# A change to a kernel

A Trainium2 kernel in raw Bass. Each change is traced through the code before it is run; then its result is given, and at the end why.

## The inputs

From the reference program:

~~~python
D_MODEL = 1024
BATCH = 1
SEQ = 256
DEPTH = 2
N_EVEN = (DEPTH + 1) // 2
N_ODD = DEPTH // 2
DN_ALPHA = (2.0 * DEPTH) ** 0.25
DN_BETA = (8.0 * DEPTH) ** -0.25
LN_EPS = 1e-5
NEG = -1e30
Q_BLOCK = 128
GM_WIDTH = D_MODEL // 2
GM_GROUPS = 4
GM_GROUP_DIM = GM_WIDTH // GM_GROUPS
GM_CHUNK = 128
MLA_HEADS = 8
MLA_NOPE = 64
MLA_ROPE = 32
MLA_V = 64
MLA_Q_RANK = D_MODEL // 4
MLA_KV_RANK = D_MODEL // 8
ROPE_BASE = 10000.0
AB_IN = 2 * GM_WIDTH + MLA_Q_RANK + MLA_KV_RANK + MLA_ROPE
AB_MIX = GM_WIDTH + MLA_HEADS * MLA_V
AB_SPLITS = (GM_WIDTH, 2 * GM_WIDTH, 2 * GM_WIDTH + MLA_Q_RANK,
             2 * GM_WIDTH + MLA_Q_RANK + MLA_KV_RANK)
NSA_HEADS = 16
NSA_GROUPS = 2
NSA_HPG = NSA_HEADS // NSA_GROUPS
NSA_DH = 64
NSA_CMP_LEN = 32
NSA_CMP_STRIDE = 16
NSA_CMP_HIDDEN = 256
NSA_SEL_LEN = 64
NSA_TOPK = 8
NSA_SEL_QBLOCK = 64
NSA_WINDOW = 512
NSA_BRANCHES = 3
NSA_KV = NSA_GROUPS * NSA_DH
C_MIX = NSA_HEADS * NSA_DH
NSA_FORCE = 1e4
MOE_GROUPS = 4
def setup_inputs(seed=0):
    out = dict(first_inputs(seed))
    for name, value in second_inputs(seed + 1).items():
        if name != "x":
            out[name + "_2"] = value
    return out
def setup_inputs(seed=0):
    import zlib
    import numpy as np
    out = dict(_drawn_inputs(seed))
    spreads = {}
    factors = {'ab_gm_ln_b': 7.038,
     'ab_mla_q_norm': 5.566,
     'ab_mla_kv_norm': 3.625,
     'c_cmp_pos': 3.972,
     'c_gate_b': 5.108,
     'moe_b_rg': 5.027,
     'moe_b_re': 5.488,
     'norm_mix_2': 7.652,
     'norm_ffn_2': 3.483,
     'attn_q_norm_2': 8.0,
     'attn_k_norm_2': 8.0,
     'moe_b_rg_2': 7.678,
     'moe_b_re_2': 6.547,
     'final_norm_2': 2.834}
    for name, (base, spread) in spreads.items():
        noise = np.random.default_rng([zlib.crc32(name.encode()), seed]).standard_normal(out[name].shape)
        drawn = base * np.exp(spread * noise) if base else spread * noise
        out[name] = __import__('jax').numpy.asarray(drawn.astype(out[name].dtype))
    for name, factor in factors.items():
        out[name] = (out[name] * factor).astype(out[name].dtype)
    return out
~~~

## The kernel

This version passes the check below. Parts that the changes do not touch are left out, as marked.

~~~python
from contextlib import ExitStack
import numpy as np
import concourse.bass as bass
from concourse import mybir
F32 = mybir.dt.float32
I32 = mybir.dt.int32
ALU = mybir.AluOpType
ACT = mybir.ActivationFunctionType
AX = mybir.AxisListType
P = 128
D = 1024
TOK = 256
TT = TOK // P
KC = D // P
NEG = -1e30
RING = 6
# ... lines 17 to 21 left out
SIDE = P // CAP
# ... lines 23 to 28 left out
FN1, FN2 = D // 4, D // 2
ALPHA = (2.0 * 2) ** 0.25
LN_EPS, RMS_EPS = 1e-5, 1e-6
CONSTS = 9
class Phase:
    def __init__(self, kind, layer, fn=0):
        self.kind, self.layer, self.fn = kind, layer, fn
        self.slot0 = 0
        self.moe = 0
        self.xt = 0
        self.h = 0
        self.ln = 0
# ... lines 41 to 45 left out
def moe_slots(fn):
    return (2 * D * fn * SIDE + fn * D * SIDE) // (P * SLOT)
def build_model(nc, a, out, plan):
    with ExitStack() as ctx:
        def sb(name, shape, dt=F32):
            return ctx.enter_context(nc.sbuf_tensor(name, shape, dt))
        def sem(name):
            return ctx.enter_context(nc.semaphore(name))
        ring = sb("ring", [P, RING, SLOT])
        X = sb("X", [P, TT, D])
        XT = sb("XT", [P, KC, TOK])
        HM = sb("HM", [P, TT, D])
        gain = sb("gain", [P, D])
        shift = sb("shift", [P, D])
# ... lines 60 to 66 stand in the diff
        ones = sb("ones", [P, P])
        zeros = sb("zeros", [P, P])
        before = sb("before", [P, P])
        causal = sb("causal", [P, P])
        iota = sb("iota", [P, CAP])
        iota_i = sb("iota_i", [P, CAP], I32)
        thresh = sb("thresh", [P, MAXPASS - 1])
        stat = sb("stat", [P, 64])
        half = sb("half", [P, 64])
        extra_f = sb("extra_f", [P, 4])
        extra_i = sb("extra_i", [1, 4, 2], I32)
        acc = ctx.enter_context(nc.psum_tensor("acc", [P, TT, D], F32))
        pa = ctx.enter_context(nc.psum_tensor("pa", [P, 2, 512], F32))
        pb = ctx.enter_context(nc.psum_tensor("pb", [P, 2, 512], F32))
# ... lines 81 to 94 left out
        ln_used = sem("ln_used")
# ... lines 96 to 98 left out
        small = sem("small_loaded")
        out_done = sem("out_done")
        phase_done = sem("phase_done")
# ... lines 102 to 115 left out
        def slot_fill(sp, q, parts):
            if q >= RING:
                sp.wait_ge(freed, q - RING + 1)
            for dst, src in parts:
                sp.dma_start(dst, src).then_inc(full[q % RING], 16)
        def bc(v, shape):
            return v.to_broadcast(shape)
# ... lines 123 to 125 left out
            def take(self, *shape, rows=P):
                n = 1
                for s in shape:
                    n *= s
                v = self.t[0:rows, self.at:self.at + n]
                self.at += n
                assert self.at <= self.t.shape[1], (self.at, self.t.shape)
                if len(shape) == 1:
                    return v
                names = " ".join(f"d{i}" for i in range(len(shape)))
                return v.rearrange(f"p ({names}) -> p {names}", **{f"d{i}": s for i, s in enumerate(shape) if i})
# ... lines 137 to 140 left out
        def input_wait(eng, ph, t=TT - 1):
# ... lines 142 to 146 left out
        def transpose_tensor(pe, src, ph=None):
            for t in range(TT):
                if ph:
                    input_wait(pe, ph, t)
                dst = by_chunk((pa, pb)[t])
# ... lines 152 to 154 left out
        def transpose_scalar(act, n, dst):
            act.wait_ge(xt_ps, 2 * n + 1)
            nc.scalar.copy(dst[:, :, 0:P], by_chunk(pa)).then_inc(xt_ready, 1)
        def transpose_vector(dve, n, dst):
            dve.wait_ge(xt_ps, 2 * n + 2)
            nc.vector.tensor_copy(dst[:, :, P:TOK], by_chunk(pb)).then_inc(xt_ready, 1)
        def gain_pool(pool, n, g, b=None):
            if n:
                pool.wait_ge(ln_used, n)
            if b is None:
                pool.dma_start(gain[:, :], g.partition_broadcast(P)).then_inc(ln_loaded, 32)
                return
            pool.dma_start(gain[:, :], g.partition_broadcast(P)).then_inc(ln_loaded, 16)
            pool.dma_start(shift[:, :], b.partition_broadcast(P)).then_inc(ln_loaded, 16)
# ... lines 169 to 175 left out
        def pow_pool(pool, cols, eps=None):
            n = served.next()
            pool.wait_ge(var_ready, n)
            x = stat[:, cols]
            if eps is not None:
                nc.gpsimd.tensor_scalar(x, x, eps, None, ALU.add).then_inc(eps_added, 1)
                pool.wait_ge(eps_added, n)
# ... lines 183 to 190 stand in the diff
        def ln_vector(dve, ph, link, mixed=False):
            dve.wait_ge(ln_loaded, 32 * (ph.ln + 1))
            v = nc.vector
            for t in range(TT):
# ... lines 195 to 197 left out
                st, mv = stat[:, 12 * t:12 * t + 12], stat[:, 24 + 2 * t:26 + 2 * t]
                link(v.scalar_tensor_tensor(x, x, ALPHA, acc[:, t, :], ALU.mult, ALU.add))
# ... lines 200 to 203 left out
                v.tensor_scalar(stat[:, 32 + t:33 + t], mv[:, 1:2], LN_EPS, None, ALU.add).then_inc(var_ready, 1)
                link(v.scalar_tensor_tensor(x, x, mv[:, 0:1], gain[:, :], ALU.subtract, ALU.mult))
                rstd_wait(dve)
                v.scalar_tensor_tensor(x, x, stat[:, 32 + t:33 + t], shift[:, :], ALU.mult, ALU.add).then_inc(h_ready, 1)
                dve.wait_ge(h_ready, TT * ph.lnh + t + 1)
            dve.sem_inc(ln_used, 1)
        junk = work[:, 9200:9200 + D]
        def mod_of(i):
            return mod[:, i * D:(i + 1) * D]
        def square_scalar(act, x, col, to=junk, ready=var_ready):
            nc.scalar.activation(to, x, ACT.Square, scale=float(D) ** -0.5, accum_out=stat[:, col:col + 1]).then_inc(squared, 1)
            act.wait_ge(squared, squares.next())
            act.sem_inc(ready, 1)
        def squares_scalar(act, first, to=junk):
            for t in range(TT):
                act.wait_ge(x_ready, first + t + 1)
                square_scalar(act, X[:, t, :], 32 + t, to)
        def scale_vector(dve, ln, link, which):
            dve.wait_ge(ln_loaded, 32 * (ln + 1))
            link(nc.vector.scalar_tensor_tensor(shift[:, :], mod_of(which + 1), 1.0, gain[:, :], ALU.add, ALU.mult))
        def modulate_vector(dve, link, which, t, h):
            v = nc.vector
            link(v.tensor_tensor(HM[:, t, :], X[:, t, :], shift[:, :], ALU.mult))
            rstd_wait(dve)
            v.scalar_tensor_tensor(HM[:, t, :], HM[:, t, :], stat[:, 32 + t:33 + t], mod_of(which), ALU.mult, ALU.add).then_inc(h_ready, 1)
            dve.wait_ge(h_ready, h)
        def gated_vector(dve, link, which, t, n):
            link(nc.vector.tensor_tensor(HM[:, t, :], acc[:, t, :], mod_of(which)[:, :], ALU.mult))
            nc.vector.tensor_tensor(X[:, t, :], X[:, t, :], HM[:, t, :], ALU.add).then_inc(x_ready, 1)
            dve.wait_ge(x_ready, n)
        def mixed_vector(dve, ph, link):
            nxt = plan[ph.i + 1]
            dve.wait_ge(row_copied, ph.rows0)
            scale_vector(dve, nxt.ln, link, 3)
            for t in range(TT):
                dve.wait_ge(mix_done, TT * ph.mix + t + 1)
                gated_vector(dve, link, 2, t, ph.x0 + t + 1)
                modulate_vector(dve, link, 3, t, TT * (nxt.h - 1) + t + 1)
            dve.sem_inc(ln_used, 1)
        area = Area(work)
        m_xg = XT[:, :, 0:P]
        m_p = area.take(TT, P)
        m_pw = area.take(TT, P)
        m_pwt = area.take(TOK)
        m_silu = area.take(512)
        m_hh = area.take(512)
# ... lines 250 to 271 left out
        def router_pool(pool, ph):
# ... lines 273 to 275 left out
            for lo, hi, n in ((0, NG, "g"), (NG, NG + NE, "e")):
                pool.dma_start(wr[:, :, lo:hi], a[f"moe_w_r{n}{s}"][ph.layer].rearrange("(k p) n -> p k n", p=P)).then_inc(wr_loaded, 16)
                pool.dma_start(br[:, lo:hi], a[f"moe_b_r{n}{s}"][ph.layer].partition_broadcast(P)).then_inc(wr_loaded, 16)
# ... lines 279 to 302 left out
        def router_vector(dve, ph, link):
# ... lines 304 to 317 left out
            v.tensor_tensor(m_g[1], lg, bc(gmax.unsqueeze(2), [P, TT, NG]), ALU.subtract).then_inc(rexp_in, 1)
# ... lines 319 to 347 left out
            dve.sem_inc(extra_ready, 1)
        def round_sync(sp, ph, g, wait_free, fills, slot_of, inc):
# ... lines 350 to 354 left out
            for i in range(n):
                dst = slot_of(i)
                wait_free(i)
                if i < n - n_down:
                    for m, w in enumerate((gate, up)):
                        src = w[ex].rearrange("j (c p r) f -> c p j (r f)", p=P, r=rows)[i]
                        sp.dma_start(dst[:, m * SLOT // 2:(m + 1) * SLOT // 2].rearrange("p (j f) -> p j f", j=SIDE), src).then_inc(fills(i), inc)
                else:
                    for m in range(2):
                        c = i - (n - n_down)
                        src = down[bass.ds(g * SIDE + m * 2, 2), c * P:(c + 1) * P, :].rearrange("j p f -> p j f")
                        sp.dma_start(dst[:, m * SLOT // 2:(m + 1) * SLOT // 2].rearrange("p (j f) -> p j f", j=2), src).then_inc(fills(i), inc)
        def round_tensor(pe, ph, r, t, wait_full, free, slot_of):
            fn = ph.fn
            src = source(ph)
# ... lines 370 to 419 left out
        def round_scalar(act, ph, r, t, freed_up, freed_all):
            fn = ph.fn
            act.wait_ge(r["gathered"], t + 1 + START)
            nc.scalar.copy(m_xg[:, 0:4, :], pa[:, 0, :].rearrange("p (k c) -> p k c", c=P)).then_inc(r["xg_copied"], 1)
            freed_up(act)
            nc.scalar.activation(m_silu[:, 0:fn], pb[:, 0, 0:fn], ACT.Silu).then_inc(r["silu_done"], 1)
            freed_all(act)
            nc.scalar.copy(m_yg[:, 0:4, :], pa[:, 0, :].rearrange("p (k c) -> p k c", c=P)).then_inc(r["y_copied"], 1)
        def round_vector(dve, ph, r, t, g, freed_all):
            fn = ph.fn
# ... lines 430 to 436 left out
            v.tensor_tensor(one, bc(iota[:, :].unsqueeze(1).unsqueeze(1), shape),
                            bc(m_rank[:, :, ex].unsqueeze(3), shape), ALU.is_equal).then_inc(r["p_ready"], 1)
            dve.wait_ge(r["p_ready"], t + 1 + START)
            dve.wait_ge(r["pwt_ps"], t + START)
            v.tensor_tensor(gated, one, bc(m_w[:, :, ex].unsqueeze(3), shape), ALU.mult).then_inc(r["pw_ready"], 1)
            v.tensor_scalar(m_rank[:, :, ex], m_rank[:, :, ex], float(CAP), None, ALU.subtract).then_inc(r["rank_next"], 1)
            dve.wait_ge(r["gathered"], t + 1 + START)
            v.tensor_copy(m_xg[:, 4:8, :], pa[:, 1, :].rearrange("p (k c) -> p k c", c=P)).then_inc(r["xg_copied"], 1)
# ... lines 445 to 447 left out
            v.tensor_tensor(m_hh[:, 0:fn], m_silu[:, 0:fn], pb[:, 1, 0:fn], ALU.mult).then_inc(r["hh_ready"], 1)
            dve.wait_ge(r["ht_ps"], t + 1 + START)
            v.tensor_copy(m_ht[:, 0:fn // P, :], pb[:, 0, 0:fn].rearrange("p (c s) -> p c s", s=P)).then_inc(r["ht_copied"], 1)
            freed_all(dve)
            v.tensor_copy(m_yg[:, 4:8, :], pa[:, 1, :].rearrange("p (k c) -> p k c", c=P)).then_inc(r["y_copied"], 1)
# ... lines 453 to 492 left out
        def moe_other(eng, ph, body, last=False):
# ... lines 494 to 516 left out
        def tables_pool(pool, link):
# ... lines 518 to 520 left out
            g.memset(half[:, :], -0.5).then_inc(consts, 1)
# ... lines 522 to 533 left out
            link(g.tensor_copy(thresh[:, :], iota_i[:, 0:MAXPASS - 1]))
            link(g.tensor_scalar(thresh[:, :], thresh[:, :], 1.0, float(CAP), ALU.add, ALU.mult))
            g.memset(extra_f[:, :], 0.0).then_inc(consts, 1)
        MODC = 6 * D // 512
        CTXC = 2 * D // 512
# ... lines 539 to 545 stand in the diff
        cond_ready, cond_silu = sem("cond_ready"), sem("cond_silu")
        part_copied, row_ps, row_copied, sel_ready = sem("part_copied"), sem("row_ps"), sem("row_copied"), sem("selectors_ready")
        work_free = sem("work_free")
        bias_loaded = sem("bias_loaded")
        rows_moved = [sem(f"rows_moved{i}") for i in range(2)]
        def rows_count(layer, n):
            done = 0
            for l in range(layer + 1):
                for m in range(n % 2, MODC if l < layer else n + 1, 2):
                    done += 32 if l == 0 and m < CTXC else 16
            return done
        def d_part(n, early):
            return work[:, 5120 + n % 2 * 512:5632 + n % 2 * 512] if n >= early else XT[:, 2 * (n % 2):2 * (n % 2) + 2, :].rearrange("p k c -> p (k c)")
        def w_mod_sync(sp, ph, layer):
            w = a["w_mod_2"][layer]
            for n in range(MODC):
                q = ph.slot_mod + n
                dst = ring[:, q % RING, :].rearrange("p (k c) -> p k c", k=KC)
                src = w[:, n * 512:(n + 1) * 512].rearrange("(k p) c -> p k c", p=P)
                slot_fill(sp, q, [(dst[:, 0:4, :], src[:, 0:4, :]), (dst[:, 4:8, :], src[:, 4:8, :])])
        def cond_vector(dve, layer):
# ... lines 567 to 573 stand in the diff
            else:
                pe.wait_ge(part_copied, MODC * layer + n)
            q = ph.slot_mod + n
            slot_wait(pe, q)
            w = ring[:, q % RING, :].rearrange("p (k c) -> p k c", k=KC)
            for r in range(2):
                for j in range(SIDE):
                    k = SIDE * r + j
                    last = nc.tensor.matmul(d_bank[j * CAP:(j + 1) * CAP, :], d_cond[:, k, :], w[:, k, :], start=(r == 0), stop=(r == 1))
            last.then_inc(freed, 1)
        def block_scalar(act, ph, layer, n, early):
            act.wait_ge(freed, ph.slot_mod + n + 1)
            if n >= 2:
                act.wait_ge(rows_moved[n % 2], rows_count(layer, n - 2))
            nc.scalar.copy(d_part(n, early), d_bank).then_inc(part_copied, 1)
        def rows_pool(pool, layer, early):
            if layer:
                pool.wait_ge(row_ps, MODC + CTXC)
            pool.dma_start(mod_rows[64:64 + MODC, :], a["b_mod_2"][layer].rearrange("(n c) -> n c", c=512)).then_inc(bias_loaded, 16)
            for n in range(MODC):
                pool.wait_ge(part_copied, MODC * layer + n + 1)
# ... lines 595 to 603 left out
        def mod_tensor(pe, ph):
            pe.wait_ge(bias_loaded, 16 * (ph.layer + 1))
            for n in (MODC - 2, MODC - 1):
                pe.wait_ge(rows_moved[n % 2], rows_count(ph.layer, n))
            blocks = mod_blocks(ph)
            for i, n in enumerate(blocks):
                if i == 0 or i == N_SHIFT_SCALE:
                    pe.wait_ge(sel_ready, 2 * ph.layer + 1 + (i > 0))
                if i >= 4:
                    pe.wait_ge(row_copied, ph.rows0 + i - 3)
                nc.tensor.matmul(mod_bank(i), d_sel[:, n, :], mod_rows[:, :], start=True, stop=True).then_inc(row_ps, 1)
            pe.wait_ge(row_copied, ph.rows0 + len(blocks))
        flat_xt = XT[:, 0:4, :].rearrange("p k c -> p (k c)")
        def mod_scalar(act, ph):
# ... lines 618 to 634 stand in the diff
            return w[i * kk * P:(i + 1) * kk * P, cols].rearrange("(k p) c -> p k c", p=P)
        def stream_sync(sp, w, q0, n, kk, width):
            for i in range(n):
                dst = ring[:, (q0 + i) % RING, 0:kk * width].rearrange("p (k c) -> p k c", k=kk)
                src = weights_of(w, slice(0, width), kk, i)
                h = kk // 2
                slot_fill(sp, q0 + i, [(dst[:, 0:h, :], src[:, 0:h, :]), (dst[:, h:kk, :], src[:, h:kk, :])])
        area = Area(work)
        area.at = 6144
# ... lines 644 to 683 left out
        def att_scalar(act, ph, sp):
            n0, n = ph.att0, ph.natt
            w = len(sp["blocks"]) * P
            for i in range(n + 3):
# ... lines 688 to 699 left out
                if 0 <= j < n:
# ... lines 701 to 703 left out
                    nc.scalar.copy(sp["pt"][:, j % 2, 0:w], acc[:, 1, 0:w]).then_inc(s_ptc, 1)
                j = i - 3
                if j >= 0 and j % sp["per_pair"] == sp["per_pair"] - 1:
                    act.wait_ge(s_pv, n0 + j + 1)
                    nc.scalar.copy(sp["out"][:, j // sp["per_pair"], :], acc[:, 0, 0:TOK]).then_inc(s_out, 1)
# ... lines 709 to 742 left out
        def out_tensor(pe, ph, q0):
            pe.wait_ge(s_out, ph.out0 + ph.nout)
            for t in range(TT):
                for c in range(KC):
# ... lines 747 to 749 left out
                    for h in range(2):
                        last = nc.tensor.matmul(acc[:, t, h * 512:(h + 1) * 512], XT[:, c, t * P:(t + 1) * P], w[:, h * 512:(h + 1) * 512],
                                                start=(c == 0), stop=(c == KC - 1))
# ... lines 753 to 758 left out
            pe.sem_inc(mix_done, 1)
        NH, HD, NKV = 16, 64, 4
        NKEY = 2 * TOK
        area = Area(work)
        g_cx = area.take(TT, D)
        g_k = work[:, 0:2048].rearrange("p (t j u e) -> p t j u e", t=4, j=NKV, u=2)
        g_hct = area.take(KC, TOK)
# ... lines 766 to 778 stand in the diff
        def gqa_spec(extra=None):
            def scores(i, banks):
                pair, t = i // TT, i % TT
                for u, keys in enumerate((g_kte, g_kto)):
                    yield banks[:, u, :], g_q[:, pair, t * P:(t + 1) * P], keys[:, 2 * pair // (NH // NKV), :]
            def values(i, weights):
                pair, t = i // TT, i % TT
                j = 2 * pair // (NH // NKV)
                for b in range(4):
                    for u in range(2):
                        yield (acc[u * HD:(u + 1) * HD, 0, t * P:(t + 1) * P], g_v[:, b, j * HD:(j + 1) * HD],
                               weights[:, (4 * u + b) * P:(4 * u + b + 1) * P], b == 0, b == 3)
            return dict(WHOLE, scores=scores, values=values, masked=False, gate=None, per_pair=TT, extra=extra, out=XT,
                        pt=work[:, 0:2048].rearrange("p (a c) -> p a c", a=2))
        def gqa_sync(sp, ph):
# ... lines 794 to 813 stand in the diff
            nc.gpsimd.memset(g_kte[HD:P, :, :], 0.0).then_inc(kt_cleared, 1)
            pool.wait_ge(kt_cleared, 1)
            nc.gpsimd.memset(g_kto[0:HD, :, :], 0.0).then_inc(kt_cleared, 1)
            pool.wait_ge(kt_cleared, 2)
            pow_pool(pool, slice(0, 48))
            rows_pool(pool, 1, G_EARLY)
        def gqa_tensor(pe, ph):
            transpose_tensor(pe, HM, ph)
            pe.wait_ge(cx_ready, 1)
            pe.wait_ge(xt_ready, 2 * (ph.xt + 1))
            transpose_tensor(pe, g_cx)
            pe.wait_ge(xt_ready, 2 * (ph.xt + 2))
            for k in range(KC):
# ... lines 827 to 842 left out
            pe.wait_ge(part_copied, MODC + G_EARLY)
# ... lines 844 to 857 left out
        def gqa_scalar(act, ph):
# ... lines 859 to 862 left out
            for t in range(TT):
                last = nc.scalar.copy(HM[:, t, :], acc[:, t, :])
# ... lines 865 to 870 left out
            nc.scalar.mul(g_q[:, 0:4, :], acc[:, 0, :].rearrange("p (k c) -> p k c", c=TOK), HD ** -0.5)
            nc.scalar.copy(g_kte[0:HD, 0:2, :], pa[0:HD, :, :])
            nc.scalar.copy(g_kto[HD:P, 0:2, :], pa[HD:P, :, :]).then_inc(qkt_copied, 1)
            att_scalar(act, ph, gqa_spec(lambda e, i: G_EARLY <= i + G_EARLY - 3 < MODC and block_scalar(e, ph, 1, i + G_EARLY - 3, G_EARLY)))
# ... lines 875 to 890 stand in the diff
            dve.wait_ge(freed, ph.slot0 + 4)
            for i, bank in enumerate((pa, pb)):
                link(v.tensor_copy(g_v[:, 2 * i:2 * i + 2, :], bank[:, :, 256:512]))
                link(v.tensor_copy(g_k[:, 2 * i:2 * i + 2, :, 0, :], bank[:, :, 0:256].rearrange("p t (j e) -> p t j e", j=NKV)))
            dve.wait_ge(q_copied, 1)
            keys = work[:, 0:2048].rearrange("p (n u e) -> p n u e", u=2, e=HD)[:, :, 0, :]
            rows = [HM[:, 0, :].rearrange("p (h e) -> p h e", e=HD), HM[:, 1, :].rearrange("p (h e) -> p h e", e=HD), keys]
            sq = g_tmp.rearrange("p (h e) -> p h e", e=HD)
            for i, x in enumerate(rows):
                link(v.tensor_tensor(sq, x, x, ALU.mult))
                link(v.tensor_reduce(stat[:, 16 * i:16 * i + 16], sq, AX.X, ALU.add))
            link(v.tensor_scalar(stat[:, 0:48], stat[:, 0:48], 1.0 / HD, RMS_EPS, ALU.mult, ALU.add))
            dve.sem_inc(var_ready, 1)
# ... lines 904 to 910 stand in the diff
                    x5 = x.rearrange("p h (a u e) -> p h a u e", a=2, u=2)
                    x1, x2 = x5[:, :, :, 0, :], x5[:, :, :, 1, :]
                    cos, sin = (bc(g_rope[:, t, s, :, :].unsqueeze(1), [P, n, 2, 16]) for s in range(2))
                    u1, u2 = (g_tmp[:, o:o + 32 * n].rearrange("p (h a e) -> p h a e", h=n, a=2) for o in (0, 512))
                    link(v.tensor_tensor(u1, x1, sin, ALU.mult))
                    link(v.tensor_tensor(u2, x2, sin, ALU.mult))
                    link(v.tensor_tensor(x1, x1, cos, ALU.mult))
                    link(v.tensor_tensor(x2, x2, cos, ALU.mult))
                    link(v.tensor_tensor(x1, x1, u2, ALU.subtract))
                    link(v.tensor_tensor(x2, x2, u1, ALU.add))
            link(v.tensor_copy(work[:, 0:2048].rearrange("p (n u e) -> p n u e", u=2, e=HD)[:, :, 1, :], keys))
            dve.sem_inc(qk_ready, 1)
            dve.wait_ge(qkt_ps, 1)
            v.tensor_scalar(g_q[:, 4:8, :], acc[:, 1, :].rearrange("p (k c) -> p k c", c=TOK), HD ** -0.5, None, ALU.mult)
            v.tensor_copy(g_kte[0:HD, 2:4, :], pb[0:HD, :, :])
            v.tensor_copy(g_kto[HD:P, 2:4, :], pb[HD:P, :, :]).then_inc(qkt_copied, 1)
            att_vector(dve, ph, gqa_spec())
# ... lines 928 to 978 stand in the diff
        NM, NOPE, ROPE, MV = 8, 64, 32, 64
        HQ = NOPE + ROPE
        GW = D // 2
        NGM = GW // P
        QR, KVR = D // 4, D // 8
        LAT = QR + KVR + ROPE
        AB_IN = 2 * GW + LAT
        wide = Area(mod)
# ... lines 987 to 991 left out
        area = Area(work)
# ... lines 993 to 996 left out
        area.at = 8720
# ... lines 998 to 1013 left out
        area = Area(work)
        area.at = 6144
# ... lines 1016 to 1056 left out
        def ab_tensor(pe, ph):
# ... lines 1058 to 1104 left out
            for h in range(NM):
                for t in range(TT):
                    at = (h % 4) * TOK + t * P
                    nc.tensor.transpose(acc[0:HQ, h // 4, at:at + P], b_q[:, t, h, :], ident[:, :])
                    at = (h % 2) * TOK + t * P
# ... lines 1110 to 1115 left out
        def ab_scalar(act, ph):
            for dst, src in (
# ... lines 1118 to 1123 left out
                act.dma_start(dst, src).then_inc(b_small, 16)
            act.dma_start(gain[:, 0:GW], a["ab_gm_ln_g"][0].partition_broadcast(P)).then_inc(b_small, 16)
            act.dma_start(gain[:, GW:D], a["ab_gm_ln_b"][0].partition_broadcast(P)).then_inc(b_small, 16)
# ... lines 1127 to 1133 left out
            nc.scalar.activation(b_u, pa[:, :, :].rearrange("p a (m c) -> p (a m) c", m=2), ACT.Gelu_apprx_tanh).then_inc(gelu_ready, 1)
            act.wait_ge(latt_ps, 1)
            nc.scalar.copy(b_latt, pb[:, :, :].rearrange("p a (m c) -> p (a m) c", m=2)[:, 0:3, :]).then_inc(latt_copied, 1)
# ... lines 1137 to 1140 left out
            nc.scalar.copy(b_vals, pa[:, :, :]).then_inc(up_copied, 1)
# ... lines 1142 to 1146 left out
        def ab_vector(dve, ph, link):
# ... lines 1148 to 1162 left out
            dve.sem_inc(ang_ready, 1)
# ... lines 1164 to 1166 left out
            dve.sem_inc(ws_ready, 1)
# ... lines 1168 to 1186 left out
            v.tensor_scalar(stat[:, 0:6], stat[:, 0:6], LN_EPS, None, ALU.add).then_inc(var_ready, 1)
# ... lines 1188 to 1192 left out
            dve.sem_inc(lat_ready, 1)
# ... lines 1194 to 1198 left out
            dve.sem_inc(vn_ready, 1)
# ... lines 1200 to 1215 left out
            dve.sem_inc(gm_read, 1)
            link(v.tensor_tensor(y, y, b_u, ALU.mult))
            dve.sem_inc(s_out, 1)
# ... lines 1219 to 1227 left out
            dve.sem_inc(b_qk, 1)
# ... lines 1229 to 1234 left out
        SH, SG, SD = 16, 2, 64
        CL, CS = 32, 16
        NB = TOK // CS - CL // CS + 1
# ... lines 1238 to 1240 left out
        CC = CL * SD // P
# ... lines 1242 to 1247 left out
        area = Area(work)
# ... lines 1249 to 1271 left out
        def nsa_spec(extra=None):
# ... lines 1273 to 1277 left out
            def values(i, weights):
                pair, br = i // 2, i % 2
                g = 2 * pair // (SH // SG)
                dst = [acc[u * SD:(u + 1) * SD, 0, 0:TOK] for u in range(2)]
# ... lines 1282 to 1284 left out
                for t in range(TT):
                    for u in range(2):
                        w = TOK - t * P
                        yield (dst[u][:, t * P:TOK], n_v[:, t, br * 2 * P + g * SD:br * 2 * P + (g + 1) * SD],
                               weights[:, t * 512 + u * w:t * 512 + (u + 1) * w], False, br == 1 and t == 1)
            return dict(CAUSAL, scores=scores, values=values, masked=True, per_pair=2, extra=extra, out=XT,
                        pt=work[:, 9200:11248].rearrange("p (a c) -> p a c", a=2),
                        gate=lambda i: n_gate[:, :, (i % 2 + 1) * SH + i // 2 * 2:(i % 2 + 1) * SH + i // 2 * 2 + 2])
        def nsa_sync(sp, ph):
# ... lines 1294 to 1297 left out
            stream_sync(sp, a["c_w_o"][0], ph.slot_mod + MODC, 2, 4, D)
        def nsa_pool(pool, ph):
            pool.wait_ge(phase_done, ph.i)
            for dst, src in ((n_w2[:, 0, :, :], a["c_w_ck2"][0].rearrange("(c p) n -> p c n", p=P)),
# ... lines 1302 to 1308 stand in the diff
            for m, fill in ((n_open, 0.0), (n_shut, NEG)):
                nc.gpsimd.affine_select(out=m, in_=m, compare_op=ALU.is_ge, fill=fill, base=-(CL - 1),
                                        pattern=[[P, TT], [-CS, NB]], channel_multiplier=1).then_inc(n_opened, 1)
            for i, z in enumerate((n_vc, n_kt[SD:P, 0, :, :, :], n_kt[0:SD, 1, :, :, :], n_pct)):
                nc.gpsimd.memset(z, 0.0).then_inc(n_cleared, 1)
                pool.wait_ge(n_cleared, i + 1)
            gain_pool(pool, ph.ln, a["ln1_g"][ph.layer], a["ln1_b"][ph.layer])
            rows_pool(pool, 0, N_EARLY)
            tile_pows(pool, None)
        def nsa_tensor(pe, ph):
# ... lines 1319 to 1364 left out
            pe.wait_ge(small, ph.small)
# ... lines 1366 to 1396 left out
        def nsa_scalar(act, ph):
# ... lines 1398 to 1402 left out
            act.wait_ge(small, ph.small)
# ... lines 1404 to 1415 left out
            for t in range(TT):
                act.wait_ge(n_tps, t + 1)
                nc.scalar.copy(n_pct[0:NB, 0:8, t * P:(t + 1) * P], acc[0:NB, 0, :].rearrange("p (h c) -> p h c", c=P)).then_inc(n_tcp, 1)
            att_scalar(act, ph, nsa_spec(lambda e, i: N_EARLY <= i + N_EARLY - 3 < MODC and block_scalar(e, ph, 0, i + N_EARLY - 3, N_EARLY)))
        def nsa_vector(dve, ph, link):
# ... lines 1421 to 1428 left out
            dve.wait_ge(small, ph.small)
            for i in range(2):
                for g in range(SG):
                    seen = pb[:, i, g * TOK:(g + 1) * TOK]
                    src = bass.AP(seen.tensor, seen.offset, [list(seen.ap[0]), [2, CC], [CS, NB]])
# ... lines 1434 to 1440 left out
            v.tensor_tensor(n_gate, n_v[:, :, 3 * P:VW], bc(n_gb.unsqueeze(1), [P, TT, 3 * SH]), ALU.add).then_inc(n_gin, 1)
# ... lines 1442 to 1456 left out
            v.tensor_tensor(n_e, n_e, bc(n_max.unsqueeze(3), [P, TT, SH, NB]), ALU.subtract).then_inc(n_xin, 1)
# ... lines 1458 to 1464 left out
            dve.sem_inc(n_pr, 1)
            for t in range(TT):
                dve.wait_ge(n_tps, t + 1)
                v.tensor_copy(n_pct[0:NB, 8:SH, t * P:(t + 1) * P], acc[0:NB, 1, :].rearrange("p (h c) -> p h c", c=P)).then_inc(n_tcp, 1)
# ... lines 1469 to 1474 left out
        def _(sp):
            if plan[0].kind == "moe":
                for s in full:
                    sp.sem_inc(s, FILL)
            sp.dma_start(X[:, :, :], a["x"].rearrange("(t p) d -> p t d", p=P)).then_inc(x_loaded, 16)
            sp.dma_start(select[:, :], a["mod_select"]).then_inc(select_loaded, 16)
            for ph in plan:
                if ph.kind != "mod":
                    dict(ab=ab_sync, nsa=nsa_sync, gqa=gqa_sync, fourier=fourier_sync, moe=moe_sync)[ph.kind](sp, ph)
            sp.wait_ge(phase_done, len(plan) + final)
# ... lines 1485 to 1487 left out
        def _(pool):
            tables_pool(pool, Link(pool, poo))
            for ph in plan:
                if ph.kind == "moe":
                    router_pool(pool, ph)
                    if ph.fn == FN1:
# ... lines 1494 to 1500 stand in the diff
                gain_pool(pool, last_ph.ln + 1, a["final_norm_2"])
                tile_pows(pool, RMS_EPS)
        @block.tensor
        def _(pe):
            if plan[0].kind == "moe":
                pe.sem_inc(freed, RING)
            pe.sem_inc(xfreed, CREDIT)
            for r in R:
                for s in r.values():
                    pe.sem_inc(s, START)
            for ph in plan:
                if ph.kind == "moe":
# ... lines 1513 to 1530 left out
        def _(dve):
# ... lines 1532 to 1535 left out
            for ph in plan:
                if ph.kind == "moe":
# ... lines 1538 to 1540 left out
                    if ph.i + 1 < len(plan) and plan[ph.i + 1].kind == "mod":
                        dve.sem_inc(work_free, 1)
# ... lines 1543 to 1549 left out
                dve.sem_inc(phase_done, 1)
                if ph.i + 1 < len(plan) and ph.fn == FN1 and plan[ph.i + 1].kind == "mod":
                    dve.sem_inc(x_ready, TT)
            if final:
                dve.wait_ge(ln_loaded, 32 * (last_ph.ln + 2))
# ... lines 1555 to 1557 left out
                dve.sem_inc(phase_done, 1)
def make_plan(kinds):
    plan = []
    slot = RING if kinds[0][0] == "moe" else 0
    moe = xt = h = ln = small = att = out_ = masked = rows = mix = x = 0
    for i, (kind, layer, fn) in enumerate(kinds):
        ph = Phase(kind, layer, fn)
        ph.i = i
        block1 = kind in ("ab", "nsa") or fn == FN1
        if not block1 and kind != "mod":
            h += 1
        ph.slot0, ph.moe, ph.xt, ph.h, ph.ln, ph.att0, ph.out0, ph.masked0 = slot, moe, xt, h, ln, att, out_, masked
        ph.natt = {"ab": 4, "nsa": 16, "gqa": 16}.get(kind, 0)
        ph.slot_mod = slot + {"nsa": 6, "gqa": 4}.get(kind, 0)
# ... lines 1572 to 1578 stand in the diff
        xt += {"mod": 0, "fourier": 0, "gqa": 2}.get(kind, 1)
# ... lines 1580 to 1586 stand in the diff
        mix += kind in ("ab", "nsa", "gqa", "fourier")
        if block1:
            x = TT
        ph.x0 = x
        x += 0 if block1 or kind == "mod" else TT
        plan.append(ph)
    return plan
def axis_tables():
    n = 16
    inv = np.float32(10000.0) ** (-np.arange(n, dtype=np.float32) / np.float32(n))
    tok = np.arange(TOK)
    ang = np.stack([(tok // 64).astype(np.float32)[:, None] * inv, (tok % 64).astype(np.float32)[:, None] * inv], 1)
    return np.stack([np.cos(ang), np.sin(ang)], 1).reshape(TOK, 4 * n).astype(np.float32)
# ... lines 1600 to 1607 stand in the diff
    return (((p // 4 == n) & (p < 64)) | (p == 64 + n % 12) ).astype(np.float32)
def by_feature(c, c_ctx):
    return np.ascontiguousarray(np.stack([c.reshape(KC, P), c_ctx.reshape(KC, P)]).transpose(2, 0, 1).reshape(P, 2 * KC))
def latent_freqs():
    return np.exp(np.float32(-np.log(10000.0)) * np.arange(16, dtype=np.float32) / np.float32(16)).astype(np.float32)[None]
def position_columns(cmp_pos):
    return np.ascontiguousarray(cmp_pos.reshape(2, 16, P).transpose(2, 0, 1).reshape(P, 32))
KINDS = [("ab", 0, 0), ("moe", 0, FN1), ("nsa", 1, 0), ("moe", 1, FN1),
         ("mod", 0, 0), ("gqa", 0, 0), ("moe", 0, FN2), ("mod", 1, 0), ("fourier", 1, 0), ("moe", 1, FN2)]
AS_THEY_ARE = """ab_w_in ab_gm_ln_g ab_gm_ln_b ab_gm_ws ab_gm_bs ab_mla_q_norm ab_mla_kv_norm ab_mla_w_uq ab_mla_w_uk
ab_mla_w_uv ab_w_o c_w_in c_w_ck1 c_w_ck2 c_w_cv1 c_w_cv2 c_gate_b c_w_o moe_w_rg moe_b_rg moe_w_re moe_b_re
moe_w_gate moe_w_up moe_w_down ln1_g ln1_b ln2_g ln2_b ctx_2 w_mod_2 b_mod_2 norm_mix_2 norm_ffn_2 attn_w_qkv_2
attn_q_norm_2 attn_k_norm_2 attn_w_o_2 fourier_w_o_2 moe_w_rg_2 moe_b_rg_2 moe_w_re_2 moe_b_re_2 moe_w1_2 moe_w3_2
# ... lines 1621 to 1639 left out
~~~

## The check

Each version is built for the chip and then run in the instruction-level simulator with its race detector on. The run must end, and the outputs must be finite and agree with the reference within bounds. A version can fail by a data race, a semaphore race, a deadlock, NaN or inf, wrong values, a read of memory that it has not written, or a refusal by the build. The simulator fills memory that was never written with NaN and refuses most reads of bytes that still belong to an earlier tile.

## Change 1, to the kernel above

~~~diff
--- before.py
+++ after.py
@@ -60,7 +60,11 @@
         mod = sb("mod", [P, 6 * D])
         mod_rows = sb("mod_rows", [P, 512])
         select = sb("select", [P, 16])
-        work = sb("work", [P, 11300])
+        early = sb("early", [P, D])
+        raw = sb("raw", [P, 2 * KC])
+        rope = sb("rope", [P, TT * 64])
+        hgain = sb("hgain", [P, 2, 64])
+        work = sb("work", [P, 11248])
         wr = sb("wr", [P, KC, 4 + NE])
         br = sb("br", [P, 4 + NE])
         ident = sb("ident", [P, P])
@@ -183,8 +187,10 @@
             else:
                 pool.sem_inc(eps_added, 1)
             nc.gpsimd.tensor_tensor(x, x, half[:, 0:cols.stop - cols.start], ALU.pow).then_inc(rstd_ready, 1)
-        def tile_pows(pool, eps):
-            for t in range(TT):
+        def tile_pows(pool, eps, between=None):
+            for t in range(TT):
+                if t and between:
+                    between(pool)
                 pow_pool(pool, slice(32 + t, 33 + t), eps)
         def rstd_wait(dve):
             dve.wait_ge(rstd_ready, awaited.next())
@@ -539,7 +545,6 @@
         area = Area(work)
         area.at = 8208
         d_cond = area.take(KC, CAP)
-        d_raw = area.take(2 * KC)
         d_sel = work[:, 6144:6144 + (MODC + CTXC) * P].rearrange("p (n c) -> p n c", c=P)
         c_mod = work[:, 9200:9200 + 2 * D]
         d_bank = acc[:, 0, 512:D]
@@ -567,7 +572,7 @@
             nc.vector.memset(d_cond, 0.0).then_inc(cond_ready, 1)
         def cond_scalar(act, ph, layer):
             act.wait_ge(cond_ready, layer + 1)
-            nc.scalar.activation(d_cond[:, :, 0:2], d_raw.rearrange("p (c k) -> p k c", c=2), ACT.Silu).then_inc(cond_silu, 1)
+            nc.scalar.activation(d_cond[:, :, 0:2], raw[:, :].rearrange("p (c k) -> p k c", c=2), ACT.Silu).then_inc(cond_silu, 1)
         def block_tensor(pe, ph, layer, n):
             if n == 0:
                 pe.wait_ge(cond_silu, layer + 1)
@@ -618,17 +623,19 @@
             act.wait_ge(work_free, ph.layer + 1)
             for lo, hi in ((0, N_SHIFT_SCALE), (N_SHIFT_SCALE, MODC + CTXC)):
                 nc.scalar.copy(d_sel[:, lo:hi, :], bc(select[:, lo:hi].unsqueeze(2), [P, hi - lo, P])).then_inc(sel_ready, 1)
-            (gqa_loads, fourier_loads)[ph.layer](act)
+            if ph.layer == 0:
+                act.wait_ge(cx_loaded, 16)
+                for t in range(TT):
+                    square_scalar(act, HM[:, t, :], 34 + t, flat_xt, cx_var)
+                act.wait_ge(cx_rstd, 2)
+                for t in range(TT):
+                    nc.scalar.mul(g_cx[:, t, :], HM[:, t, :], stat[:, 34 + t:35 + t]).then_inc(cx_normed, 1)
             for i, n in enumerate(mod_blocks(ph)):
                 if ph.layer == 1 and i == N_SHIFT_SCALE:
                     squares_scalar(act, ph.x0 - TT, flat_xt)
                 act.wait_ge(row_ps, ph.rows0 + i + 1)
                 dst = mod[:, n * 512:(n + 1) * 512] if n < MODC else c_mod[:, (n - MODC) * 512:(n - MODC + 1) * 512]
                 nc.scalar.copy(dst, mod_bank(i)).then_inc(row_copied, 1)
-                if ph.layer == 0 and n == MODC + CTXC - 1:
-                    act.wait_ge(g_small, 16 * G_SMALL)
-                    for t in range(TT):
-                        square_scalar(act, g_cx[:, t, :], 34 + t, flat_xt, cx_var)
             if ph.layer == 0:
                 squares_scalar(act, ph.x0 - TT, flat_xt)
         def weights_of(w, cols, kk, i):
@@ -766,13 +773,10 @@
         g_q = g_hct
         g_v = area.take(4, NKV * HD)
         g_tmp = area.take(D)
-        area.at = 8800
-        g_rope_flat = area.take(TT, 64)
-        g_rope = g_rope_flat.rearrange("p t (s a e) -> p t s a e", s=2, a=2)
-        g_gain = area.take(2, HD)
+        g_rope = rope[:, :].rearrange("p (t s a e) -> p t s a e", t=TT, s=2, a=2)
         g_kte = work[:, 9200:11248].rearrange("p (j t) -> p j t", j=NKV)
         g_kto = work[:, 6144:8192].rearrange("p (j t) -> p j t", j=NKV)
-        cx_var, cx_rstd = sem("context_squares"), sem("context_rstd")
+        cx_loaded, cx_var, cx_rstd, cx_normed = sem("context_loaded"), sem("context_squares"), sem("context_rstd"), sem("context_normed")
         cx_ready, kt_cleared, q_copied = sem("context_ready"), sem("keys_cleared"), sem("q_copied")
         qk_ready, qkt_ps, qkt_copied = sem("qk_ready"), sem("qkt_ps"), sem("qkt_copied")
         G_EARLY = 8
@@ -794,20 +798,7 @@
             stream_sync(sp, a["attn_w_qkv_2"][0], ph.slot0, 4, 2, D + 2 * NKV * HD)
             w_mod_sync(sp, ph, 1)
             stream_sync(sp, a["attn_w_o_2"][0], ph.slot_mod + MODC, 2, 4, D)
-        g_small, G_SMALL = sem("gqa_small_loaded"), 6
-        def gqa_loads(act):
-            act.dma_start(g_cx, a["ctx_2"][0].rearrange("(t p) d -> p t d", p=P)).then_inc(g_small, 16)
-            act.dma_start(g_tmp, a["norm_mix_2"][0].partition_broadcast(P)).then_inc(g_small, 16)
-            act.dma_start(g_rope_flat, a["rope_axes"].rearrange("(t p) e -> p t e", p=P)).then_inc(g_small, 16)
-            act.dma_start(g_gain[:, 0, :], a["attn_q_norm_2"][0].partition_broadcast(P)).then_inc(g_small, 16)
-            act.dma_start(g_gain[:, 1, :], a["attn_k_norm_2"][0].partition_broadcast(P)).then_inc(g_small, 16)
-            act.dma_start(d_raw, a["cond"]).then_inc(g_small, 16)
         def gqa_pool(pool, ph):
-            pool.wait_ge(cx_var, TT)
-            cx = stat[:, 34:34 + TT]
-            nc.gpsimd.tensor_scalar(cx, cx, RMS_EPS, None, ALU.add).then_inc(cx_rstd, 1)
-            pool.wait_ge(cx_rstd, 1)
-            nc.gpsimd.tensor_tensor(cx, cx, half[:, 0:TT], ALU.pow).then_inc(cx_rstd, 1)
             tile_pows(pool, RMS_EPS)
             pool.wait_ge(cx_ready, 1)
             pool.wait_ge(row_ps, ph.rows0)
@@ -875,16 +866,16 @@
         def gqa_vector(dve, ph, link):
             v = nc.vector
             cond_vector(dve, 1)
-            dve.wait_ge(g_small, 16 * G_SMALL)
+            dve.wait_ge(small, ph.small)
             dve.wait_ge(row_copied, ph.rows0 - MODC + N_SHIFT_SCALE)
-            link(v.scalar_tensor_tensor(shift[:, :], mod_of(1), 1.0, g_tmp, ALU.add, ALU.mult))
-            link(v.scalar_tensor_tensor(c_mod[:, D:], c_mod[:, D:], 1.0, g_tmp, ALU.add, ALU.mult))
+            link(v.scalar_tensor_tensor(shift[:, :], mod_of(1), 1.0, early[:, :], ALU.add, ALU.mult))
+            link(v.scalar_tensor_tensor(c_mod[:, D:], c_mod[:, D:], 1.0, early[:, :], ALU.add, ALU.mult))
             for t in range(TT):
                 modulate_vector(dve, link, 0, t, TT * (ph.h - 1) + t + 1)
-            dve.wait_ge(cx_rstd, 2)
+            dve.wait_ge(cx_normed, TT)
             for t in range(TT):
                 link(v.tensor_tensor(g_cx[:, t, :], g_cx[:, t, :], c_mod[:, D:], ALU.mult))
-                link(v.scalar_tensor_tensor(g_cx[:, t, :], g_cx[:, t, :], stat[:, 34 + t:35 + t], c_mod[:, 0:D], ALU.mult, ALU.add))
+                link(v.tensor_tensor(g_cx[:, t, :], g_cx[:, t, :], c_mod[:, 0:D], ALU.add))
             dve.sem_inc(cx_ready, 1)
             transpose_vector(dve, ph.xt, XT)
             transpose_vector(dve, ph.xt + 1, g_hct)
@@ -904,7 +895,7 @@
             rstd_wait(dve)
             for i, x in enumerate(rows):
                 link(v.tensor_tensor(x, x, bc(stat[:, 16 * i:16 * i + 16].unsqueeze(2), [P, 16, HD]), ALU.mult))
-                link(v.tensor_tensor(x, x, bc(g_gain[:, i // 2, :].unsqueeze(1), [P, 16, HD]), ALU.mult))
+                link(v.tensor_tensor(x, x, bc(hgain[:, i // 2, :].unsqueeze(1), [P, 16, HD]), ALU.mult))
             for t in range(TT):
                 for x in (rows[t], keys[:, t * NKV:(t + 1) * NKV, :]):
                     n = x.shape[1]
@@ -928,51 +919,69 @@
             mixed_vector(dve, ph, link)
         GD = D // 4
         area = Area(work)
-        f_tab_flat = area.take(2, 4 * TOK)
-        f_tab = f_tab_flat.rearrange("p t (s n) -> p t s n", s=4)
+        f_tab = early[:, :].rearrange("p (t s n) -> p t s n", t=TT, s=2)
         f_a = area.take(KC, 2 * TOK)
-        f_gain = work[:, 9200:9200 + D]
-        f_small, F_SMALL = sem("fourier_small_loaded"), 2
-        f_ps, f_copied, f_done = sem("dft_ps"), sem("dft_copied"), sem("dft_done")
+        f_loaded = sem("dft_tables_loaded")
+        f_ps, f_done = sem("dft_ps"), sem("dft_done")
+        f_copied = [sem(f"dft_copied{i}") for i in range(2)]
         def fourier_sync(sp, ph):
             stream_sync(sp, a["fourier_w_o_2"][0], ph.slot0, 2, 4, D)
-        def fourier_loads(act):
-            act.dma_start(f_gain, a["norm_mix_2"][1].partition_broadcast(P)).then_inc(f_small, 16)
-            act.dma_start(f_tab_flat, a["dft"].rearrange("(t p) n -> p t n", p=P)).then_inc(f_small, 16)
+        def ahead_pool(pool, ph):
+            if plan[ph.i + 1].layer == 0:
+                pool.wait_ge(phase_done, ph.i)
+                pool.dma_start(HM[:, :, :], a["ctx_2"][0].rearrange("(t p) d -> p t d", p=P)).then_inc(cx_loaded, 16)
+            else:
+                pool.wait_ge(cx_ready, 1)
+                pool.dma_start(early[:, :].rearrange("p (t n) -> p t n", t=TT), a["dft"].rearrange("(t p) n -> p t n", p=P)).then_inc(f_loaded, 16)
+                gain_pool(pool, plan[ph.i + 2].ln, a["norm_mix_2"][1])
+        def context_pow(pool):
+            pool.wait_ge(cx_var, TT)
+            cx = stat[:, 34:34 + TT]
+            nc.gpsimd.tensor_scalar(cx, cx, RMS_EPS, None, ALU.add).then_inc(cx_rstd, 1)
+            pool.wait_ge(cx_rstd, 1)
+            nc.gpsimd.tensor_tensor(cx, cx, half[:, 0:TT], ALU.pow).then_inc(cx_rstd, 1)
         def fourier_pool(pool, ph):
             tile_pows(pool, RMS_EPS)
         def fourier_tensor(pe, ph):
             input_wait(pe, ph)
-            pe.wait_ge(f_small, 16 * F_SMALL)
+            pe.wait_ge(f_loaded, 16)
             for c in range(KC):
                 if c >= 4:
-                    pe.wait_ge(f_copied, c - 3)
+                    pe.wait_ge(f_copied[c % 2], c // 2 - 1)
                 for t in range(TT):
-                    last = nc.tensor.matmul((pa, pb)[c // 2 % 2][:, c % 2, :], HM[:, t, c * P:(c + 1) * P], f_tab[:, t, 0:2, :],
+                    last = nc.tensor.matmul((pa, pb)[c // 2 % 2][:, c % 2, :], HM[:, t, c * P:(c + 1) * P], f_tab[:, t, :, :],
                                             start=(t == 0), stop=(t == 1))
                 last.then_inc(f_ps, 1)
-            pe.wait_ge(f_copied, KC)
+            for i in range(2):
+                pe.wait_ge(f_copied[i], KC // 2)
             for c in range(KC):
                 g = c // 2
                 for i in range(2):
                     for s in range(2):
-                        last = nc.tensor.matmul(acc[:, c // 4, (c % 4) * TOK:(c % 4 + 1) * TOK], f_tab[:, i, 2 + s, (c % 2) * P:(c % 2 + 1) * P],
+                        last = nc.tensor.matmul(acc[:, c // 4, (c % 4) * TOK:(c % 4 + 1) * TOK], f_tab[:, i, s, (c % 2) * P:(c % 2 + 1) * P],
                                                 f_a[:, 2 * g + i, s * TOK:(s + 1) * TOK], start=(i + s == 0), stop=(i + s == 2))
             last.then_inc(f_done, 1)
             out_tensor(pe, ph, ph.slot0)
         def fourier_scalar(act, ph):
+            for c in range(1, KC, 2):
+                act.wait_ge(f_ps, c + 1)
+                ps = (pa, pb)[c // 2 % 2][:, c % 2, :]
+                nc.scalar.copy(f_a[:, c, 0:TOK], ps[:, 0:TOK])
+                nc.scalar.mul(f_a[:, c, TOK:], ps[:, TOK:], -1.0).then_inc(f_copied[1], 1)
             act.wait_ge(f_done, 1)
             nc.scalar.copy(XT[:, 0:4, :], acc[:, 0, :].rearrange("p (k c) -> p k c", c=TOK)).then_inc(s_out, 1)
         def fourier_vector(dve, ph, link):
             v = nc.vector
             dve.wait_ge(row_copied, ph.rows0 - MODC + N_SHIFT_SCALE)
-            dve.wait_ge(f_small, 16 * F_SMALL)
-            link(v.scalar_tensor_tensor(shift[:, :], mod_of(1), 1.0, f_gain, ALU.add, ALU.mult))
+            scale_vector(dve, ph.ln, link, 0)
             for t in range(TT):
                 modulate_vector(dve, link, 0, t, TT * (ph.h - 1) + t + 1)
-            for c in range(KC):
+            dve.sem_inc(ln_used, 1)
+            for c in range(0, KC, 2):
                 dve.wait_ge(f_ps, c + 1)
-                v.tensor_copy(f_a[:, c, :], (pa, pb)[c // 2 % 2][:, c % 2, :]).then_inc(f_copied, 1)
+                ps = (pa, pb)[c // 2 % 2][:, c % 2, :]
+                v.tensor_copy(f_a[:, c, 0:TOK], ps[:, 0:TOK])
+                v.tensor_scalar(f_a[:, c, TOK:], ps[:, TOK:], -1.0, None, ALU.mult).then_inc(f_copied[0], 1)
             dve.wait_ge(f_done, 1)
             v.tensor_copy(XT[:, 4:8, :], acc[:, 1, :].rearrange("p (k c) -> p k c", c=TOK)).then_inc(s_out, 1)
             mixed_vector(dve, ph, link)
@@ -1302,7 +1311,11 @@
                              (n_w2[:, 1, :, :], a["c_w_cv2"][0].rearrange("(c p) n -> p c n", p=P)),
                              (n_pos, a["cmp_pos_cols"]), (n_gb, a["c_gate_b"][0].partition_broadcast(P))):
                 pool.dma_start(dst, src).then_inc(small, 16)
-            pool.dma_start(d_raw, a["cond"]).then_inc(small, 16)
+            for dst, src in ((raw[:, :], a["cond"]), (early[:, :], a["norm_mix_2"][0].partition_broadcast(P)),
+                             (rope[:, :].rearrange("p (t e) -> p t e", t=TT), a["rope_axes"].rearrange("(t p) e -> p t e", p=P)),
+                             (hgain[:, 0, :], a["attn_q_norm_2"][0].partition_broadcast(P)),
+                             (hgain[:, 1, :], a["attn_k_norm_2"][0].partition_broadcast(P))):
+                pool.dma_start(dst, src).then_inc(small, 16)
             nc.gpsimd.memset(n_open, 1.0).then_inc(n_opened, 1)
             nc.gpsimd.memset(n_shut, 0.0).then_inc(n_opened, 1)
             pool.wait_ge(n_opened, 2)
@@ -1494,7 +1507,10 @@
                         gain_pool(pool, ph.ln, a["ln2_g"][ph.layer], a["ln2_b"][ph.layer])
                     else:
                         gain_pool(pool, ph.ln, a["norm_ffn_2"][ph.layer])
-                    tile_pows(pool, None if ph.fn == FN1 else RMS_EPS)
+                    if ph.i + 1 < len(plan) and plan[ph.i + 1].kind == "mod":
+                        ahead_pool(pool, ph)
+                    before_gqa = ph.fn == FN1 and ph.i + 1 < len(plan) and plan[ph.i + 1].kind == "mod"
+                    tile_pows(pool, None if ph.fn == FN1 else RMS_EPS, context_pow if before_gqa else None)
                 elif ph.kind != "mod":
                     dict(ab=ab_pool, nsa=nsa_pool, gqa=gqa_pool, fourier=fourier_pool)[ph.kind](pool, ph)
             if final:
@@ -1572,7 +1588,7 @@
         ph.rows0 = rows
         rows += {0: 16, 1: 12}[layer] if kind == "mod" else 0
         ph.nout = {"ab": 5, "nsa": 8, "gqa": 8, "fourier": 2}.get(kind, 0)
-        small += 16 * {"ab": 0, "nsa": 5, "moe": 0, "gqa": 0, "fourier": 0, "mod": 0}[kind]
+        small += 16 * {"ab": 0, "nsa": 9, "moe": 0, "gqa": 0, "fourier": 0, "mod": 0}[kind]
         ph.small = small
         slot += ph.slots()
         moe += kind == "moe"
@@ -1580,7 +1596,7 @@
         att += ph.natt
         out_ += ph.nout
         masked += ph.natt if kind in ("ab", "nsa") else 0
-        ln += kind not in ("mod", "gqa", "fourier")
+        ln += kind not in ("mod", "gqa")
         ph.lnh = h
         h += block1
         ph.mix = mix
@@ -1600,8 +1616,7 @@
 def dft_tables():
     i = np.arange(TOK)
     ang = 2 * np.pi * (np.outer(i, i) % TOK) / TOK
-    c, s = np.cos(ang) / 16, np.sin(ang) / 16
-    return np.concatenate([c, s, c, -s], 1).astype(np.float32)
+    return np.concatenate([np.cos(ang) / 16, np.sin(ang) / 16], 1).astype(np.float32)
 def mod_selectors():
     p = np.arange(P)[:, None]
     n = np.arange(16)[None]
~~~

### Trace

1. The hunks, in order.
   - SBUF: adds `early`, `raw`, `rope`, `hgain`; `work` goes from 11300 to 11248.
   - `tile_pows` gains `between`.
   - `d_raw` goes; `cond_scalar` reads `raw`.
   - `mod_scalar`: the context squares move to the front, read HM and write `g_cx`.
   - `g_rope` becomes a view of `rope`; semaphores `cx_loaded` and `cx_normed` are added.
   - `gqa_loads` and the context pow leave gqa.
   - `gqa_vector` reads `early` and `hgain` and waits on `small` and `cx_normed`.
   - Fourier: the table goes to `early`, the gain to `gain`, and `f_copied` is split by parity. `ahead_pool` and `context_pow` are new.
   - `nsa_pool` makes five small loads where it made one.
   - Pool's program calls `ahead_pool` before `tile_pows`.
   - `make_plan`: `small` for nsa is 9, and `ln` counts fourier.
   - `dft_tables` is halved to `[c, s]`.

2. Space. New bytes per partition are 4096 + 64 + 512 + 512 = 5184, less 52*4 = 208, net 4976. `w_mod_sync` splits a slot as 8 by 512, so SLOT is 4096 and `ring` is 98304. X, XT and HM add 24576; gain and shift 8192; mod 24576; mod_rows 2048; select 64; work 44992; the new tensors 5184. That makes 207936. Five 128-column tables add 2560, stat and half 512, and iota and iota_i at CAP 32 add 256, giving 211264. thresh, the extras, wr and br remain. NE is set in left-out lines; at 16, wr and br take 720, leaving about 212 KB against about 212,800 usable. The sum fits on that reading.

3. Does `work` at 11248 cover its users? `c_mod`, `g_kte` and the nsa `pt` end exactly at 11248. Some Area layouts are left out, so their ends cannot be formed; nothing printed exceeds the bound.

4. Context path in `mod_scalar`, layer 0. Pool, in moe phase i=3, waits `phase_done` >= 3 and loads HM, adding 16 to `cx_loaded`. Activation waits `work_free` 1 and `cx_loaded` 16, then squares into stat columns 34 and 35 and raises `cx_var` to 2. Could `context_pow` block the layer norm? `tile_pows` serves t=0 first, then waits `cx_var` 2. Activation needs only `work_free`, which the Vector program raises before that phase's `phase_done`, and the DMA. Neither printed wait needs the t=1 pow. `cx_rstd` goes to 1, then 2, and Activation scales HM into `g_cx`, raising `cx_normed` to 2. Vector waits `cx_normed` TT = 2 before using `g_cx`. This closes. Whether the moe body uses HM at FN1 is in left-out lines.

5. Small loads. nsa now issues 4 + 5 = 9 DMAs, and `small += 16*9` matches. `gqa_vector` waits `small` at `ph.small` = 144, the full total, so `early` and `hgain` have landed. `rope` is covered by the same wait.

6. Overwrite of `early`. `ahead_pool` for layer 1 waits `cx_ready` 1. Vector raises it after both linked reads of `early`, so the table load follows them.

7. Fourier arithmetic. The first product gives [C·h, S·h]; the copies negate the second half, so table [c, s] on [A, -B] gives cA - sB. The old table had c and -s with +B, so the values are equal. `f_copied[c % 2]` at c=4 waits 1 on parity 0, which is chunk 0; c=5 waits 1 on parity 1, chunk 1; c=7 waits 2, chunk 3. Each bank was vacated by c-4: c=4 and c=0 share `pa[:,0]`. Parity also keeps Activation on bank 1 and Vector on bank 0 of each pair. Each final wait is 4. This closes.

8. Gain numbering. By `make_plan`, `ln` is ab 0, moe 1, nsa 2, moe 3, gqa 4 (no step), moe i=6 4, mod 5, fourier i=8 5, moe i=9 6, final 7. Loads 0 to 7 match the final wait of 32*8. Is each load's `ln_used` wait reachable where Pool issues it?

9. Pool's order in moe i=6: `router_pool`; `gain_pool(4)`; then `ahead_pool`, since plan[7] is mod. There it waits `cx_ready`, loads the table, and calls `gain_pool(pool, plan[8].ln = 5, ...)`. With n=5 it runs `pool.wait_ge(ln_used, 5)`. Only after that does Pool reach `tile_pows(pool, RMS_EPS)`.

10. Who raises `ln_used` to 5? The four block-one layer norms bring it to 4, as the numbering and the wait of `gain_pool(4)` imply. The fifth increment is at the end of `mixed_vector` in gqa: `dve.sem_inc(ln_used, 1)`, after the loop of `modulate_vector(dve, link, 3, t, ...)`.

11. What does that loop need? `modulate_vector` calls `rstd_wait(dve)`. The gqa Vector program takes five such waits: two for modulate 0, one for the query/key norm, two in `mixed_vector`. `gqa_pool` serves `tile_pows` (2) and `pow_pool(pool, slice(0, 48))` (1), three in all. The fourth and fifth must come from the `tile_pows` of moe i=6. Fourier confirms the pattern: four waits, two from `fourier_pool`, two from moe i=9.

12. Could another pow fill the count? `rstd_ready` is raised only in `pow_pool`, and every later `pow_pool` lies behind the same Pool wait. Could another increment release `ln_used`? In the passing numbering, six increments (four layer norms and two `mixed_vector`) exactly serve the final gain load at old n=6. The new fourier increment comes later. So Pool waits `ln_used` 5, Vector waits the fourth rstd, and neither moves. `context_pow` is not involved in this phase.

13. Does anything fail earlier? Phases 0 to 5 show no fault in printed lines. The riskiest unseen points are HM under FN1 moe and the tight space total. The circular wait at the gqa to moe i=6 boundary has no timing dependence: Pool's instruction order fixes it on every schedule. The forecast is a hang.

Verdict before the run: it deadlocks (chance of passing: 4 in 100).

### Result

The version deadlocked.

~~~text
DeadlockException: Deadlock detected!
simulate(): machine quiescent with 40 timeline(s) still parked — deadlock:
  core 0 I-1294: parked on SemWait { wait: SyncWait { sync_type: semaphore, id: 119, ant_name: Some("ln_used"), wait_mode: sem_ge_imm, wait_value: Some(5), wait_reg: None }, receive_overhead_ns: 8 }
  core 0 I-3860: parked on SemWait { wait: SyncWait { sync_type: semaphore, id: 110, ant_name: Some("h_ready"), wait_mode: sem_ge_imm, wait_value: Some(11), wait_reg: None }, receive_overhead_ns: 29 }
~~~

## Trying a fix

Steps 9 to 12 found this: `ln_used` at 5 is Pool's early load of the Fourier gain; `h_ready` at 11 is the first normalised tile of `mixed_vector`, its waiter likely Tensor. The load must follow moe's `tile_pows`; `fourier_pool` supplies that order and already carries `ph.ln`.

~~~diff
--- before.py
+++ after.py
@@ -934,5 +934,4 @@
                 pool.wait_ge(cx_ready, 1)
                 pool.dma_start(early[:, :].rearrange("p (t n) -> p t n", t=TT), a["dft"].rearrange("(t p) n -> p t n", p=P)).then_inc(f_loaded, 16)
-                gain_pool(pool, plan[ph.i + 2].ln, a["norm_mix_2"][1])
         def context_pow(pool):
             pool.wait_ge(cx_var, TT)
@@ -942,4 +941,5 @@
             nc.gpsimd.tensor_tensor(cx, cx, half[:, 0:TT], ALU.pow).then_inc(cx_rstd, 1)
         def fourier_pool(pool, ph):
+            gain_pool(pool, ph.ln, a["norm_mix_2"][1])
             tile_pows(pool, RMS_EPS)
         def fourier_tensor(pe, ph):
~~~

Pool now serves both moe pows before it waits for `ln_used` 5, so gqa's `mixed_vector` can finish and raise it. Load 5 still precedes load 6, and `scale_vector` waits for 32*6, so the counts are unchanged. No space is added. The build and the phases up to gqa have already run; what remains includes a fault in the Fourier phase that the hang hid, such as the halved table, the parity counts or a race on `f_a`. Chance of passing: 88 in 100.

The patched version passed the check.

The run confirms that serving the moe pows before the wait for `ln_used` ends the deadlock; the patched version was not run on a chip. With the fifth increment at the end of `mixed_vector`, the patch cures the fault and gives up no prefetch: Pool may not load `gain` before `ln_used` is 5, and after the moe pows the wait for it is the next thing in Pool's program. The table load stays early too. "The load must follow moe's `tile_pows`" holds only while the fifth increment ends `mixed_vector`. The waiter on `h_ready` was a guess at left-out lines.

## Why change 1 failed

The rule that decides: an engine issues its program in order, so a wait holds back all that stands behind it. Before the change Activation loaded the Fourier gain into a part of `work`, without a wait on `ln_used`, and Pool reached the pows of moe i=6 with no wait for `ln_used` 5 in front of them. The Trainium skill's page on debugging hangs names an unsatisfiable set of semaphore waits as a cause; a chip would hang likewise (not run).

The trace in hindsight. The forecast was right. Steps 9 to 12 decided it. Step 1 says that the context squares write `g_cx`; they write `flat_xt`, and the `nc.scalar.mul` after them writes `g_cx`, as step 4 has it. Step 12's count holds on a recount: old `ln` stepped six times, the last phase had `ln` 5, and the final call `last_ph.ln + 1` gave n = 6, served by four layer norms and two `mixed_vector` increments. Step 2 took NE as 16, a guess, and steps 3 and 4 left Area ends and HM's use in moe open; the build succeeded, so the space fits, and the patched version passes with those lines unchanged.

To carry over. When a prefetch is moved ahead of other work on an in-order engine, check that the increment its buffer-free wait needs does not itself depend on the work now queued behind it.
